# A change to a kernel

A Trainium2 kernel in raw Bass for eight cores. Each change is traced through the code before it is run; then its result is given, and at the end why.

## The inputs

From the reference program:

~~~python
D_MODEL = 1024
BATCH = 4
SEQ = 4096
DEPTH = 1
N_META = 16
CONV_WIDTH = D_MODEL
CONV_KERNEL = 31
POOL_WIDTH = D_MODEL
POOL_WINDOWS = (2, 4, 8, 16)
N_POOL_GROUPS = len(POOL_WINDOWS)
POOL_GROUP_DIM = POOL_WIDTH // N_POOL_GROUPS
N_BRANCHES = 2
D_FF = int(math.ceil(8 * D_MODEL / 3 / 256) * 256)
D_IN = 2 * CONV_WIDTH + POOL_WIDTH + N_BRANCHES * D_MODEL
RMS_EPS = 1e-6
LN_EPS = 1e-5
kernel_name = "hybrid_conv_pool_gated_encoder_block"
def setup_inputs(seed: int = 0) -> dict:
    key = jax.random.key(seed)
    ks = jax.random.split(key, 24)
    f32 = jnp.float32
    L, D = DEPTH, D_MODEL
    def nrm(k, shape, fan_in):
        return jax.random.normal(k, shape, f32) * (fan_in ** -0.5)
    def gain(k, shape):
        return 1.0 + 0.05 * jax.random.normal(k, shape, f32)
    return {
        "x": jax.random.normal(ks[0], (BATCH, SEQ, D), f32),
        "meta_tokens": jax.random.normal(ks[1], (N_META, D), f32),
        "g_mix": gain(ks[2], (L, D)),
        "w_in": nrm(ks[3], (L, D, D_IN), D),
        "b_gate": 0.02 * jax.random.normal(ks[4], (L, N_BRANCHES * D), f32),
        "w_dw": nrm(ks[5], (L, CONV_KERNEL, CONV_WIDTH), CONV_KERNEL),
        "b_dw": 0.02 * jax.random.normal(ks[6], (L, CONV_WIDTH), f32),
        "ln_g": gain(ks[7], (L, CONV_WIDTH)),
        "ln_b": 0.02 * jax.random.normal(ks[8], (L, CONV_WIDTH), f32),
        "w_conv_out": nrm(ks[9], (L, CONV_WIDTH, D), CONV_WIDTH),
        "w_pool": nrm(ks[10], (L, N_POOL_GROUPS, POOL_GROUP_DIM, POOL_GROUP_DIM), POOL_GROUP_DIM),
        "pool_scale": gain(ks[11], (L, POOL_WIDTH)),
        "w_pool_out": nrm(ks[12], (L, POOL_WIDTH, D), POOL_WIDTH),
        "w_o": nrm(ks[13], (L, D, D), D),
        "g_ffn": gain(ks[14], (L, D)),
        "w_ffn_gate": nrm(ks[15], (L, D, D_FF), D),
        "w_ffn_up": nrm(ks[16], (L, D, D_FF), D),
        "w_ffn_down": nrm(ks[17], (L, D_FF, D), D_FF),
        "g_final": gain(ks[18], (D,)),
    }
~~~

## The kernel

This version passes the check below.

~~~python
import numpy as np
import ml_dtypes
import concourse.bass as bass
import concourse.mybir as mybir
from concourse.bass_utils import run_bass_kernel_spmd
F32 = mybir.dt.float32
BF16 = mybir.dt.bfloat16
ALU = mybir.AluOpType
AF = mybir.ActivationFunctionType
D = 1024
KC = 8
SEQ = 4096
BATCH = 4
NMETA = 16
DFF = 2816
NFC = DFF // 128
NCORES = 8
TOK = 2048
TT = 1024
NT = TOK // TT
NB = TT // 512
HALO = 15
EXT = TT + 2 * HALO + 1
REPW = EXT - 3
EXTP = 1056
XROWS = TOK + 2 * HALO + 2
WINS = (2, 4, 8, 16)
RMS_EPS = 1e-6
LN_EPS = 1e-5
GRAN = 64
PSUM_G0 = 10_000_000
RING = 21
UNIT = 1024
PC_BGA, PC_BGB, PC_BDW, PC_LNG, PC_LNB, PC_PSC = 0, 8, 16, 24, 32, 40
PC_COLS = 48
P1_STEPS = ["v0", "v1", "p6", "v2", "p7", "c0", "v3", "c1", "w3", "p4", "v4", "c2", "p5", "v5", "c3", "w2",
            "p2", "v6", "c4", "v7", "c5", "p3", "w1", "p0", "c6", "w0", "p1", "c7"]
P2_STEPS = ["G0", "G1", "P0", "P1", "G2", "P2", "G3", "Y0.0", "Y1.0", "Y2.0", "Y0.1", "Y1.1", "Y2.1", "P3", "Y3.0", "Y3.1"]
for _c in range(4, KC):
    P2_STEPS += [f"G{_c}", f"P{_c}", f"Y{_c}.0", f"Y{_c}.1"]
START = """L3 I4 A0 B0 T0 I4 L4 A1 E0d W1 B1 T1 I4 L5 A2 E1d W1 B2 T2 A3 E2d B3 G00 T3 L6 A4 E3a W1 B4 H00 T4 L7 A5 E4d W1 B5
V00 G10 T5 C0 A6 E5a W1 B6 H10 G01 T6 A7 E6d W1 B7 V10 H01 T7 A8 E7a V01 B8 G11 H11 T8 W2 E8d G02 H02 V11 V02 R0
G12 H12 V12 S0""".split()
def unit_order():
    names = []
    for st in P1_STEPS:
        c = st[1:]
        if st[0] == "v":
            names += [f"val{c}", f"gate{c}"]
        elif st[0] == "p":
            names.append(f"pool{c}")
        elif st[0] == "c":
            names.append(f"cl{c}")
        elif st[0] == "w":
            names += [f"pr{2 * int(c)}", f"pr{2 * int(c) + 1}"]
    for st in P2_STEPS:
        c = st[1:].split(".")[0]
        if st[0] == "G":
            names += [f"gA{c}", f"gB{c}"]
        elif st[0] == "Y" and f"co{c}" not in names:
            names.append(f"co{c}")
    names += [f"wo{k}" for k in range(KC)]
    for f in range(NFC):
        names += [f"fg{f}", f"fu{f}"]
    names += [f"fd{h}_{t}" for h in range(2) for t in range(NFC // 2)]
    return names
UNITS = unit_order()
NU = len(UNITS)
class Prod:
    def __init__(self, sem, inc):
        self.sem = sem
        self.inc = inc
        self.count = 0
class Rec(Prod):
    def __init__(self, name, sem, is_pe=False):
        super().__init__(sem, 1)
        self.name = name
        self.is_pe = is_pe
        self.ops = []
        self.waited = {}
class Sched:
    def __init__(self, nc):
        self.nc = nc
        self.bases = {}
        self.lw = {}
        self.rd = {}
        self.gcache = {}
    def gran(self, ap):
        name = ap.tensor.name
        if name not in self.bases:
            return ()
        key = (name, ap.offset, tuple(ap.ap), str(ap.dtype))
        g = self.gcache.get(key)
        if g is not None:
            return g
        base = self.bases[name]
        esz = mybir.dt.size(ap.dtype)
        dims = [(int(s), int(c)) for (s, c) in list(ap.ap)[1:]]
        if not dims:
            dims = [(1, 1)]
        ls, lc = dims[-1]
        outer = dims[:-1]
        span = ((lc - 1) * abs(ls) + 1) * esz if ls != 0 else esz
        pitch, parts = int(ap.ap[0][0]), int(ap.ap[0][1])
        p0, free = (int(ap.offset) // pitch, int(ap.offset) % pitch) if pitch > 0 else (0, int(ap.offset))
        groups = range(p0 // 32, (p0 + parts - 1) // 32 + 1)
        offs = [free * esz]
        for (s, c) in outer:
            if s == 0 or c == 1:
                continue
            offs = [o + i * s * esz for o in offs for i in range(c)]
        gs = set()
        for o in offs:
            lo = (base + o)
            hi = lo + span
            gs.update(4 * t + q for t in range(lo // GRAN, (hi - 1) // GRAN + 1) for q in groups)
        g = frozenset(gs)
        self.gcache[key] = g
        return g
    def _deps(self, rg, wg, prod, val):
        deps = {}
        def upd(p, v):
            if deps.get(p, 0) < v:
                deps[p] = v
        lw, rd = self.lw, self.rd
        for g in rg:
            w = lw.get(g)
            if w is not None:
                upd(*w)
        for g in wg:
            w = lw.get(g)
            if w is not None:
                upd(*w)
            r = rd.get(g)
            if r:
                for p, v in r.items():
                    upd(p, v)
        for g in rg:
            r = rd.get(g)
            if r is None:
                rd[g] = {prod: val}
            else:
                r[prod] = val
        for g in wg:
            lw[g] = (prod, val)
            rd[g] = None
        return deps
    def _waits(self, rec, deps):
        for p, v in deps.items():
            if p is rec:
                if rec.is_pe:
                    continue
                assert v <= rec.count, "self-dependency on unsignaled op"
            if rec.waited.get(p, 0) >= v:
                continue
            rec.waited[p] = v
            rec.ops.append(("wait", p.sem, v))
    def _sets(self, reads, writes, xr, xw):
        rg = set(xr)
        for a in reads:
            rg.update(self.gran(a))
        wg = set(xw)
        for a in writes:
            wg.update(self.gran(a))
        return rg, wg
    def op(self, rec, fn, reads, writes, signal=True, xr=(), xw=()):
        rg, wg = self._sets(reads, writes, xr, xw)
        deps = self._deps(rg, wg, rec, rec.count + 1)
        self._waits(rec, deps)
        rec.ops.append(("ins", fn, signal))
        if signal:
            rec.count += 1
    def dma(self, rec, dsem, out_ap, in_ap, xr=(), xw=(), val=None):
        rg, wg = self._sets([in_ap], [out_ap], xr, xw)
        if val is None:
            val = dsem.count + 16
        deps = self._deps(rg, wg, dsem, val)
        self._waits(rec, deps)
        rec.ops.append(("dma", out_ap, in_ap, dsem.sem))
        dsem.count += 16
    def wait_prod(self, rec, prod):
        if prod.count > 0 and rec.waited.get(prod, 0) < prod.count:
            rec.waited[prod] = prod.count
            rec.ops.append(("wait", prod.sem, prod.count))
def replay(e, rec):
    for o in rec.ops:
        if o[0] == "wait":
            e.wait_ge(o[1], o[2])
        elif o[0] == "ins":
            r = o[1](e)
            if o[2]:
                r.then_inc(rec.sem, 1)
        else:
            e.dma_start(out=o[1], in_=o[2]).then_inc(o[3], 16)
def build_nc():
    nc = bass.Bass("TRN2", target_bir_lowering=False)
    S = Sched(nc)
    xe = nc.dram_tensor("xe", [XROWS, D], F32, kind="ExternalInput")
    wst = nc.dram_tensor("wst", [NU, 128, UNIT], F32, kind="ExternalInput")
    wp_d = nc.dram_tensor("wpt", [4, 128, 512], F32, kind="ExternalInput")
    pc_d = nc.dram_tensor("pc", [128, PC_COLS], F32, kind="ExternalInput")
    gb_d = nc.dram_tensor("gb", [128, 3 * D], F32, kind="ExternalInput")
    id_d = nc.dram_tensor("ident", [128, 128], BF16, kind="ExternalInput")
    ic_d = nc.dram_tensor("invc", [128, 32], F32, kind="ExternalInput")
    out_d = nc.dram_tensor("out", [TOK, D], F32, kind="ExternalOutput")
    base0 = (nc.sbuf_base + 63) // 64 * 64
    top = nc.sbuf_top
    def alloc_at(name, shape, dt, off):
        t = nc.alloc_sbuf_tensor_at(name, list(shape), dt, offset=off)
        S.bases[t.name] = off
        return t
    class Area:
        def __init__(self, start, end):
            self.cur = start
            self.end = end
        def get(self, name, shape, dt):
            size = int(np.prod(shape[1:])) * mybir.dt.size(dt)
            off = self.cur
            self.cur += (size + 63) // 64 * 64
            assert self.cur <= self.end, (name, self.cur, self.end)
            return alloc_at(name, shape, dt, off)
    fix = Area(base0, top)
    ring = [fix.get(f"wr{i}", [128, UNIT], BF16) for i in range(RING)]
    wpf = fix.get("wpf", [128, KC, D], BF16)
    uT = fix.get("uT", [128, KC, EXTP], BF16)
    gb = fix.get("gb_s", [128, 3, D], F32)
    pc = fix.get("pc_s", [128, PC_COLS], F32)
    ident = fix.get("ident_s", [128, 128], BF16)
    ones = fix.get("ones_s", [128, 128], F32)
    nhalf = fix.get("nhalf_s", [128, 16], F32)
    hsum = fix.get("hsum", [128, 8, 16], F32)
    lnst = fix.get("lnst", [128, 32], F32)
    invc = fix.get("invc_s", [128, 32], F32)
    NST = 12
    stats = fix.get("stats", [128, NST, 16], F32)
    tmp8 = fix.get("tmp8", [128, 16], F32)
    R0 = fix.cur
    NUB = 4
    ff = Area(R0, top)
    h1 = [ff.get(f"h1_{s}", [128, D], F32) for s in range(8)]
    vT = ff.get("vT", [128, KC, TT], BF16)
    f_start = ff.cur
    fT = ff.get("fT", [128, NFC, TT], BF16)
    f_end = ff.cur
    sgf = [ff.get(f"sgf{i}", [128, 512], F32) for i in range(2)]
    s_end = ff.cur
    xt = [ff.get(f"xt{i}", [128, D], F32) for i in range(3)]
    ub_start = ff.cur
    ub = [ff.get(f"ub{i}", [128, D], BF16) for i in range(NUB)]
    sqj = ff.get("sqj", [128, D], BF16)
    m0 = Area(R0, f_start)
    d_sb = m0.get("d_sb", [128, KC, NB, 512], F32)
    m2T = m0.get("m2T", [128, KC, TT], BF16)
    actT = alloc_at("actT", [128, KC, NB, 1024], BF16, R0)
    m1 = Area(f_start, f_end)
    aT = [m1.get(f"aT{i}", [128, EXTP], BF16) for i in range(3)]
    m1d = Area(ub_start, ub_start + NUB * 2048 + 2048)
    rep = [(m1 if i < 2 else m1d).get(f"rep{i}", [128, 4, EXTP], BF16) for i in range(3)]
    wpt = [m1.get(f"wpt{i}", [128, 512], F32) for i in range(2)]
    wps = [m1.get(f"wps{i}", [128, 512], BF16) for i in range(4)]
    s1 = m1.get("s1", [128, EXTP], F32)
    s2 = m1.get("s2", [128, EXTP], F32)
    psb = m1.get("psb", [128, EXTP], F32)
    m1b = Area(f_end, s_end)
    sg = [m1b.get(f"sg{i}", [128, 512], F32) for i in range(2)]
    m1c = Area(s_end, s_end + 12288)
    acc_s = m1c.get("acc_s", [128, NB, 512], F32)
    acc_q = m1c.get("acc_q", [128, NB, 512], F32)
    sq = [m1c.get(f"sq{i}", [128, 512], F32) for i in range(2)]
    m2 = Area(f_start, s_end)
    mergedT = m2.get("mergedT", [128, KC, TT], BF16)
    m2b = Area(ub_start, ub_start + NUB * 2048)
    sgA = [(m2 if i < 6 else m2b).get(f"sgA{i}", [128, 512], F32) for i in range(8)]
    sgB = [(m2 if i < 6 else m2b).get(f"sgB{i}", [128, 512], F32) for i in range(8)]
    tn = [m2.get(f"tn{i}", [128, 512], F32) for i in range(4)]
    psum = []
    for i in range(8):
        t = nc.alloc_psum_tensor(f"ps{i}", [128, 512], F32)
        S.bases[t.name] = PSUM_G0 * GRAN + i * 2048
        psum.append(t)
    psum_bf = [p.bitcast(BF16) for p in psum]
    bank = [0]
    def nb():
        b = bank[0]
        bank[0] = (b + 1) % 8
        return b
    def sem(name):
        return nc.alloc_semaphore(name)
    PE = Rec("pe", sem("s_pe"), is_pe=True)
    ACT = Rec("act", sem("s_act"))
    DVE = Rec("dve", sem("s_dve"))
    POOL = Rec("pool", sem("s_pool"))
    SP = Rec("sp", sem("s_sp"))
    gb_sem = [Prod(sem(f"d_gb{i}"), 16) for i in range(3)]
    tr_sem = [Prod(sem(f"d_tr{i}"), 16) for i in range(2)]
    wpt_sem = [Prod(sem(f"d_wpt{i}"), 16) for i in range(2)]
    cst = [Prod(sem(f"d_cst{i}"), 16) for i in range(3)]
    ring_sem = [Prod(sem(f"d_wr{i}"), 16) for i in range(RING)]
    xt_sem = [Prod(sem(f"d_xt{i}"), 16) for i in range(3)]
    xh_sem = [Prod(sem(f"d_xh{i}"), 16) for i in range(8)]
    out_sem = [Prod(sem(f"d_out{i}"), 16) for i in range(9)]
    rep_sem = [Prod(sem(f"d_rep{i}"), 16) for i in range(3)]
    def pcc(col, c):
        return pc[:, col + c:col + c + 1]
    seq = [n for i in range(NT) for n in range(NU) if i == 0 or not UNITS[n].startswith("pr")]
    wstate = {"next": 0, "li": 0, "freed": 0, "lead": 8}
    def load_next():
        li = wstate["next"]
        n = seq[li]
        S.dma(POOL, ring_sem[li % RING], ring[li % RING][:], wst.ap()[n])
        wstate["next"] = li + 1
    def prefetch(limit=None):
        end = min(len(seq), wstate["freed"] + RING)
        if limit is not None:
            end = min(end, wstate["next"] + limit)
        while wstate["next"] < end:
            load_next()
    def take(name):
        li = wstate["li"]
        assert UNITS[seq[li]] == name, (UNITS[seq[li]], name)
        assert li < wstate["next"], name
        wstate["li"] = li + 1
        return ring[li % RING]
    def rel(k=1):
        wstate["freed"] += k
        room = wstate["li"] + wstate["lead"] - wstate["next"]
        if room > 0:
            prefetch(min(room, k + 1))
    stat_i = [0]
    def stat_slot():
        i = stat_i[0]
        stat_i[0] = (i + 1) % NST
        return stats[:, i, :]
    def mm(out, lhsT, rhs, start, stop, signal):
        S.op(PE, lambda e: e.matmul(out, lhsT=lhsT, rhs=rhs, start=start, stop=stop),
             [lhsT, rhs], [out], signal=signal)
    def mm8(bk, w, rhs_of, n, cc=0):
        for k in range(KC):
            mm(psum[bk][:, 0:n], w[:, k * 128:(k + 1) * 128], rhs_of(k), k == 0, k == KC - 1, k == KC - 1)
    def rms_rstd(src, n):
        st = stat_slot()
        ms, rs, me = st[0:n, 0:1], st[0:n, 1:2], st[0:n, 2:3]
        S.op(ACT, lambda e: e.activation(out=sqj[0:n, :], in_=src, func=AF.Square, scale=1.0 / 32.0, accum_out=ms),
             [src], [sqj[0:n, :], ms])
        S.op(DVE, lambda e: e.tensor_scalar(out=me, in0=ms, scalar1=RMS_EPS, scalar2=None, op0=ALU.add), [ms], [me])
        S.op(POOL, lambda e: e.tensor_tensor(out=rs, in0=me, in1=nhalf[0:n, 0:1], op=ALU.pow), [me, nhalf[0:n, 0:1]], [rs])
        return rs
    def norm_chain(src, n, gidx, q):
        norm_scale(src, n, gidx, q, rms_rstd(src, n))
    def norm_scale(src, n, gidx, q, rs):
        u = ub[q][0:n, :]
        g_ap = gb[0:n, gidx, :]
        S.op(DVE, lambda e: e.scalar_tensor_tensor(out=u, in0=src, scalar=rs, in1=g_ap, op0=ALU.mult, op1=ALU.mult),
             [src, rs, g_ap], [u])
    def transpose_mm(n, q):
        b = nb()
        pb = psum_bf[b]
        idn = ident[0:n, 0:n]
        for k in range(KC):
            o = pb[:, k * 128:k * 128 + n]
            i_ = ub[q][0:n, k * 128:(k + 1) * 128]
            S.op(PE, lambda e, o=o, i_=i_: e.transpose(out=o, in_=i_, identity=idn), [i_, idn], [o],
                 signal=(k == KC - 1))
        return b
    def transpose_evict(n, dstT, col0, b, eng=None):
        pb = psum_bf[b]
        src3 = pb[:].rearrange("p (k c) -> p k c", k=KC)[:, :, 0:n]
        dst3 = dstT[:, :, col0:col0 + n]
        if eng is DVE:
            S.op(DVE, lambda e: e.tensor_copy(out=dst3, in_=src3), [src3], [dst3])
        else:
            S.op(ACT, lambda e: e.activation(out=dst3, in_=src3, func=AF.Copy), [src3], [dst3])
    def xbar_transpose(rec, dsem, out_ap, in_ap):
        rg, wg = S._sets([in_ap], [out_ap], (), ())
        S._waits(rec, S._deps(rg, wg, dsem, dsem.count + 16))
        dsem.count += 16
        rec.ops.append(("ins", lambda e: e.dma_start_transpose(out_ap, in_ap).then_inc(dsem.sem, 16), False))
    def norm_transpose(n, dstT, col0, q, eng=None):
        transpose_evict(n, dstT, col0, transpose_mm(n, q), eng)
    SUBS = [(r, min(128, EXT - r)) for r in range(0, EXT, 128)]
    xbuf = {}
    def s0_load(i, idx):
        r, n = SUBS[idx]
        row0 = i * TT + r
        if i == 0 and idx < 8:
            buf, sm = h1[idx], xh_sem[idx]
        else:
            buf, sm = xt[idx % 3], xt_sem[idx % 3]
        xbuf[(i, idx)] = buf
        n = (n + 15) // 16 * 16
        S.dma(SP, sm, buf[0:n, :], xe.ap()[row0:row0 + n, :])
    def s0_chain(i, idx):
        r, n = SUBS[idx]
        n = (n + 15) // 16 * 16
        norm_chain(xbuf[(i, idx)][0:n, :], n, 0, idx % NUB)
    def s0_transpose(i, idx):
        r, n = SUBS[idx]
        n = (n + 15) // 16 * 16
        xbar_transpose(SP, tr_sem[idx % 2], uT[:, :, r:r + n], ub[idx % NUB][0:n, :])
    COLS = [(0, 352), (352, 352), (704, 351)]
    vg_w = {}
    def half_mm(c, bi, w):
        if c not in vg_w:
            vg_w[c] = (take(f"val{c}"), take(f"gate{c}"))
        c0, n = COLS[bi]
        bk = nb()
        mm8(bk, vg_w[c][w], lambda k: uT[:, k, c0:c0 + n], n)
        return bk
    def vg_mm(c, bi):
        if bi == 0:
            vg_w.pop(c, None)
        bg = half_mm(c, bi, 1)
        return half_mm(c, bi, 0), bg
    def vg_evict(c, bi, banks):
        bv, bg = banks
        c0, n = COLS[bi]
        sgo = sg[bi % 2][:, 0:n]
        pgi, pvi = psum[bg][:, 0:n], psum[bv][:, 0:n]
        ao = aT[c % 3][:, c0:c0 + n]
        S.op(ACT, lambda e: e.activation(out=sgo, in_=pgi, func=AF.Tanh, scale=0.5), [pgi], [sgo])
        S.op(DVE, lambda e: e.scalar_tensor_tensor(out=ao, in0=sgo, scalar=1.0, in1=pvi, op0=ALU.add, op1=ALU.mult),
             [pvi, sgo], [ao])
    def vg_block(c, bi):
        vg_evict(c, bi, vg_mm(c, bi))
    def im2col(c):
        st = c % 3
        tot = rep_sem[st].count + 16 * 16
        for s_ in range(4):
            for j in range(4):
                o = rep[st][32 * s_:32 * s_ + 32, j, 0:REPW]
                i_ = aT[c % 3][32 * j:32 * j + 32, s_:s_ + REPW]
                S.dma(SP, rep_sem[st], o, i_, val=tot)
    def vg_done(c):
        rel(2)
        im2col(c)
    def conv(c):
        st = c % 3
        bia = pcc(PC_BDW, c)
        cl = take(f"cl{c}")
        for b in range(NB):
            bc = nb()
            for q in range(8):
                for j in range(4):
                    o = psum[bc][32 * j:32 * j + 32, :]
                    lt = cl[:, (j * 8 + q) * 32:(j * 8 + q + 1) * 32]
                    r_ = rep[st][:, j, b * 512 + 4 * q:b * 512 + 4 * q + 512]
                    S.op(PE, lambda e, o=o, lt=lt, r_=r_, q=q, j=j: e.matmul(
                        o, lhsT=lt, rhs=r_, start=(q == 0), stop=(q == 7), tile_position=(0, 32 * j)),
                        [lt, r_], [o], signal=(q == 7 and j == 3))
            dso, pci = d_sb[:, c, b, :], psum[bc][:]
            S.op(ACT, lambda e, dso=dso, pci=pci: e.activation(out=dso, in_=pci, func=AF.Identity, bias=bia, scale=0.5),
                 [pci, bia], [dso])
            sqo = acc_q[:, b, :] if c == 0 else sq[b][:]
            S.op(ACT, lambda e, dso=dso, sqo=sqo: e.activation(out=sqo, in_=dso, func=AF.Square), [dso], [sqo])
            if c > 0:
                a_s, a_q = acc_s[:, b, :], acc_q[:, b, :]
                p_s = d_sb[:, 0, b, :] if c == 1 else a_s
                S.op(DVE, lambda e, a_s=a_s, p_s=p_s, dso=dso: e.tensor_tensor(out=a_s, in0=p_s, in1=dso, op=ALU.add),
                     [p_s, dso], [a_s])
                S.op(DVE, lambda e, a_q=a_q, sqo=sqo: e.tensor_tensor(out=a_q, in0=a_q, in1=sqo, op=ALU.add),
                     [a_q, sqo], [a_q])
        rel(1)
    def poolcols(i, c):
        wp = take(f"pool{c}")
        for (c0, n) in COLS:
            bp = nb()
            mm8(bp, wp, lambda k: uT[:, k, c0:c0 + n], n)
            po, pi_ = psb[:, c0:c0 + n], psum[bp][:, 0:n]
            S.op(ACT, lambda e, po=po, pi_=pi_: e.activation(out=po, in_=pi_, func=AF.Copy), [pi_], [po])
        rel(1)
        g = c // 2
        w = WINS[g]
        srcb, width = psb, EXT
        step, tgl = 1, 0
        while step < w:
            dstb = (s1, s2)[tgl]
            nw = width - step
            a0, a1, do = srcb[:, 0:nw], srcb[:, step:step + nw], dstb[:, 0:nw]
            S.op(DVE, lambda e, do=do, a0=a0, a1=a1: e.tensor_tensor(out=do, in0=a0, in1=a1, op=ALU.add), [a0, a1], [do])
            srcb, width = dstb, nw
            step *= 2
            tgl ^= 1
        off = HALO - w // 2
        Sw, pm = srcb[:, off:off + TT], psb[:, HALO:HALO + TT]
        mo = m2T[:, c, :]
        S.op(DVE, lambda e: e.scalar_tensor_tensor(out=mo, in0=Sw, scalar=1.0 / w, in1=pm, op0=ALU.mult, op1=ALU.subtract),
             [Sw, pm], [mo])
        if i == NT - 1:
            Sw8 = srcb[:, off + TT - 8:off + TT]
            ic8 = invc[:, g * 8:(g + 1) * 8]
            p8 = psb[:, HALO + TT - 8:HALO + TT]
            t8 = tmp8[:, 0:8]
            mo8 = m2T[:, c, TT - 8:TT]
            S.op(DVE, lambda e: e.tensor_tensor(out=t8, in0=Sw8, in1=ic8, op=ALU.mult), [Sw8, ic8], [t8])
            S.op(DVE, lambda e: e.tensor_tensor(out=mo8, in0=t8, in1=p8, op=ALU.subtract), [t8, p8], [mo8])
    def wp_load(g):
        S.dma(SP, wpt_sem[g % 2], wpt[g % 2][:], wp_d.ap()[g])
    def wp_scale(g):
        for k in range(2):
            so, si, sc = wps[g][:, k * 256:(k + 1) * 256], wpt[g % 2][:, k * 256:(k + 1) * 256], pcc(PC_PSC, 2 * g + k)
            S.op(DVE, lambda e, so=so, si=si, sc=sc: e.tensor_scalar(out=so, in0=si, scalar1=sc, scalar2=None, op0=ALU.mult),
                 [si, sc], [so])
    def wpool(g):
        rows = [take(f"pr{2 * g + k}") for k in range(2)]
        for cc in range(2):
            for h in range(2):
                bw = nb()
                for k in range(2):
                    mm(psum[bw][:], wps[g][:, k * 256 + cc * 128:k * 256 + cc * 128 + 128],
                       rows[k][:, h * 512:(h + 1) * 512], k == 0, k == 1, k == 1)
                wo_, wi = wpf[:, 2 * g + cc, h * 512:(h + 1) * 512], psum[bw][:]
                S.op(ACT, lambda e, wo_=wo_, wi=wi: e.activation(out=wo_, in_=wi, func=AF.Copy), [wi], [wo_])
        rel(2)
    def ln_sums(b):
        bk = nb()
        for w, acc in ((0, acc_s), (1, acc_q)):
            for j in range(4):
                o = psum[bk][:, w * 4 + j:w * 4 + j + 1]
                mm(o, acc[:, b, j * 128:j * 128 + 128], ones[:, 0:1], True, True, w == 1 and j == 3)
        mean4, msq4, rstd4 = (lnst[:, b * 16 + 4 * k:b * 16 + 4 * k + 4] for k in range(3))
        ps4, pq4 = psum[bk][:, 0:4], psum[bk][:, 4:8]
        S.op(DVE, lambda e: e.tensor_scalar(out=mean4, in0=ps4, scalar1=1.0 / D, scalar2=None, op0=ALU.mult), [ps4], [mean4])
        S.op(DVE, lambda e: e.tensor_tensor(out=msq4, in0=mean4, in1=mean4, op=ALU.mult), [mean4], [msq4])
        S.op(DVE, lambda e: e.scalar_tensor_tensor(out=msq4, in0=pq4, scalar=1.0 / D, in1=msq4, op0=ALU.mult, op1=ALU.subtract),
             [pq4, msq4], [msq4])
        S.op(DVE, lambda e: e.tensor_scalar(out=msq4, in0=msq4, scalar1=LN_EPS, scalar2=None, op0=ALU.add), [msq4], [msq4])
        S.op(POOL, lambda e: e.tensor_tensor(out=rstd4, in0=msq4, in1=nhalf[:, 0:4], op=ALU.pow), [msq4, nhalf[:]], [rstd4])
    def ln_spread(b, w):
        src = lnst[:, b * 16 + 8 * w:b * 16 + 8 * w + 4]
        dg = tn[w * 2 + b][:]
        o3 = dg.rearrange("p (j t) -> p j t", j=4)
        i0 = ident[:].unsqueeze(1).to_broadcast([128, 4, 128])
        i1 = src.unsqueeze(2).to_broadcast([128, 4, 128])
        S.op(DVE, lambda e: e.tensor_tensor(out=o3, in0=i0, in1=i1, op=ALU.mult), [ident[:], src], [dg])
    def ln_bcast(b, w):
        bm = nb()
        dg = tn[w * 2 + b][:]
        mm(psum[bm][:], ones[:], dg, True, True, True)
        dst, pmi = (acc_s, acc_q)[w][:, b, :], psum[bm][:]
        S.op(ACT, lambda e: e.activation(out=dst, in_=pmi, func=AF.Copy), [pmi], [dst])
    ti = [0]
    lnq = []
    def ln_chunk(c, b):
        mean, rstd = acc_s[:, b, :], acc_q[:, b, :]
        t = tn[ti[0] % 4][:]
        ti[0] += 1
        dso, ao = d_sb[:, c, b, :], actT[:, c, b, 0:512]
        lg, lb = pcc(PC_LNG, c), pcc(PC_LNB, c)
        S.op(DVE, lambda e: e.tensor_tensor(out=t, in0=dso, in1=mean, op=ALU.subtract), [dso, mean], [t])
        S.op(DVE, lambda e: e.tensor_tensor(out=t, in0=t, in1=rstd, op=ALU.mult), [t, rstd], [t])
        S.op(ACT, lambda e: e.activation(out=ao, in_=t, func=AF.Silu, bias=lb, scale=lg), [t, lg, lb], [ao])
    def ln_step():
        if lnq:
            c, b = lnq.pop(0)
            ln_chunk(c, b)
    ln_plan = {
        (0, 0): (lambda: ln_sums(0),),
        (0, 1): (lambda: ln_sums(1),),
        (0, 2): (lambda: ln_spread(0, 0), lambda: ln_spread(0, 1)),
        (0, 3): (lambda: ln_bcast(0, 0), lambda: ln_spread(1, 0), lambda: ln_spread(1, 1)),
        (1, 0): (lambda: ln_bcast(0, 1), lambda: lnq.extend((k, 0) for k in range(KC))),
        (1, 1): (lambda: ln_bcast(1, 0),),
        (1, 2): (lambda: ln_bcast(1, 1), lambda: lnq.extend((k, 1) for k in range(KC))),
    }
    def gates(c):
        wa, wb = take(f"gA{c}"), take(f"gB{c}")
        g = 0
        for b in range(NB):
            c0 = HALO + b * 512
            for w, dst, col in ((wa, sgA, PC_BGA), (wb, sgB, PC_BGB)):
                bk = nb()
                mm8(bk, w, lambda k: uT[:, k, c0:c0 + 512], 512)
                o, p_, bia = dst[(c % 4) * 2 + b][:], psum[bk][:], pcc(col, c)
                S.op(ACT, lambda e, o=o, p_=p_, bia=bia: e.activation(out=o, in_=p_, func=AF.Tanh, bias=bia, scale=0.5),
                     [p_, bia], [o])
                for fn in ln_plan.get((c, g), ()):
                    fn()
                ln_step()
                g += 1
        rel(2)
    def pool_out(c):
        for b in range(NB):
            bk = nb()
            for k in range(KC):
                mm(psum[bk][:], wpf[:, k, c * 128:(c + 1) * 128], m2T[:, k, b * 512:(b + 1) * 512], k == 0, k == KC - 1, k == KC - 1)
            t, p_ = sgB[(c % 4) * 2 + b][:], psum[bk][:]
            S.op(DVE, lambda e, t=t, p_=p_: e.scalar_tensor_tensor(out=t, in0=t, scalar=1.0, in1=p_, op0=ALU.add, op1=ALU.mult),
                 [p_, t], [t])
            ln_step()
    co_w = {}
    def conv_out(c, b):
        if b == 0:
            co_w[c] = take(f"co{c}")
        w = co_w[c]
        bk = nb()
        mm8(bk, w, lambda k: actT[:, k, b, 0:512], 512)
        ta, tb, p_ = sgA[(c % 4) * 2 + b][:], sgB[(c % 4) * 2 + b][:], psum[bk][:]
        mo = mergedT[:, c, b * 512:(b + 1) * 512]
        S.op(DVE, lambda e: e.scalar_tensor_tensor(out=ta, in0=ta, scalar=1.0, in1=p_, op0=ALU.add, op1=ALU.mult), [ta, p_], [ta])
        S.op(DVE, lambda e: e.tensor_tensor(out=mo, in0=ta, in1=tb, op=ALU.add), [ta, tb], [mo])
        ln_step()
    def xres_load(i, s):
        r0 = i * TT + HALO + s * 128
        S.dma(SP, xt_sem[s % 3], xt[s % 3][:], xe.ap()[r0:r0 + 128, :])
    def wo_tile(i, s, wos):
        for h in range(2):
            bo = nb()
            for k in range(KC):
                mm(psum[bo][:], mergedT[:, k, s * 128:(s + 1) * 128], wos[k][:, h * 512:(h + 1) * 512],
                   k == 0, k == KC - 1, k == KC - 1 or (h == 1 and s == 7))
            ho, xi, poi = h1[s][:, h * 512:(h + 1) * 512], xt[s % 3][:, h * 512:(h + 1) * 512], psum[bo][:]
            S.op(DVE, lambda e, ho=ho, xi=xi, poi=poi: e.scalar_tensor_tensor(out=ho, in0=poi, scalar=0.5, in1=xi,
                                                                              op0=ALU.mult, op1=ALU.add), [poi, xi], [ho])
        if s + 3 < 8:
            xres_load(i, s + 3)
    ff_w = {}
    fi = [0]
    def ffn(f, b):
        if b == 0:
            ff_w[f] = (take(f"fg{f}"), take(f"fu{f}"))
        wg, wu = ff_w[f]
        bg, bu = nb(), nb()
        mm8(bg, wg, lambda k: vT[:, k, b * 512:(b + 1) * 512], 512)
        mm8(bu, wu, lambda k: vT[:, k, b * 512:(b + 1) * 512], 512)
        so, pgi, pui = sgf[fi[0] % 2][:], psum[bg][:], psum[bu][:]
        fi[0] += 1
        fo = fT[:, f, b * 512:(b + 1) * 512]
        S.op(ACT, lambda e: e.activation(out=so, in_=pgi, func=AF.Silu), [pgi], [so])
        S.op(DVE, lambda e: e.tensor_tensor(out=fo, in0=pui, in1=so, op=ALU.mult), [pui, so], [fo])
        if b == NB - 1:
            rel(2)
    def down(i, h):
        wd = []
        for s in range(8):
            bd = nb()
            for jf in range(NFC):
                t, j = jf // 2, jf % 2
                if s == 0 and j == 0:
                    wd.append(take(f"fd{h}_{t}"))
                last_use = s == 7 and j == 1
                mm(psum[bd][:], fT[:, jf, s * 128:(s + 1) * 128], wd[t][:, j * 512:(j + 1) * 512],
                   jf == 0, jf == NFC - 1, jf == NFC - 1 or last_use)
                if last_use and h == 0:
                    rel(1)
            ho, pdi = h1[s][:, h * 512:(h + 1) * 512], psum[bd][:]
            S.op(DVE, lambda e, ho=ho, pdi=pdi: e.tensor_tensor(out=ho, in0=pdi, in1=ho, op=ALU.add), [pdi, ho], [ho])
            sh = hsum[:, s, h:h + 1]
            S.op(ACT, lambda e, ho=ho, sh=sh: e.activation(out=sqj[:, 0:512], in_=ho, func=AF.Square, scale=1.0 / 32.0,
                                                           accum_out=sh), [ho], [sqj[:, 0:512], sh])
            if h == 1:
                st = stat_slot()
                me, rs = st[:, 0:1], st[:, 1:2]
                s0_, s1_ = hsum[:, s, 0:1], hsum[:, s, 1:2]
                S.op(DVE, lambda e, me=me, s0_=s0_, s1_=s1_: e.scalar_tensor_tensor(
                    out=me, in0=s0_, scalar=RMS_EPS, in1=s1_, op0=ALU.add, op1=ALU.add), [s0_, s1_], [me])
                S.op(POOL, lambda e, me=me, rs=rs: e.tensor_tensor(out=rs, in0=me, in1=nhalf[:, 0:1], op=ALU.pow),
                     [me, nhalf[:, 0:1]], [rs])
                r0 = i * TT + s * 128
                parts = 2 if (s == 7 and i == NT - 1) else 1
                w_ = D // parts
                for p_ in range(parts):
                    hs, gf = h1[s][:, p_ * w_:(p_ + 1) * w_], gb[:, 2, p_ * w_:(p_ + 1) * w_]
                    S.op(DVE, lambda e, hs=hs, rs=rs, gf=gf: e.scalar_tensor_tensor(out=hs, in0=hs, scalar=rs, in1=gf,
                                                                                    op0=ALU.mult, op1=ALU.mult), [hs, rs, gf], [hs])
                    S.dma((ACT, SP)[p_], (out_sem[s], out_sem[8])[p_], out_d.ap()[r0:r0 + 128, p_ * w_:(p_ + 1) * w_], hs)
        if h == 1:
            rel(NFC // 2)
    def run_p1(i, steps):
        for st in steps:
            k = int(st[1:])
            if st[0] == "v":
                for bi in range(3):
                    vg_block(k, bi)
                vg_done(k)
            elif st[0] == "p":
                poolcols(i, k)
            elif st[0] == "c":
                conv(k)
            elif i == 0:
                wpool(k)
    zt = alloc_at("zt", [128, 512], BF16, f_start)
    grow = alloc_at("grow", [1, D], F32, f_start + 1024)
    g_sem = Prod(sem("d_grow"), 16)
    S.dma(SP, g_sem, grow[:], gb_d.ap()[0:1, 0:D])
    s0_load(0, 0)
    S.dma(SP, cst[0], ident[:], id_d.ap())
    s0_load(0, 1)
    s0_load(0, 2)
    s0_load(0, 8)
    S.op(POOL, lambda e: e.memset(zt[:], 0.0), [], [zt[:]])
    S.op(POOL, lambda e: e.memset(nhalf[:], -0.5), [], [nhalf[:]])
    S.op(POOL, lambda e: e.memset(ones[:], 1.0), [], [ones[:]])
    warm_i, warm_o = nhalf[:, 0:1], stats[:, 0, 3:4]
    S.op(ACT, lambda e: e.activation(out=warm_o, in_=warm_i, func=AF.Silu), [warm_i], [warm_o])
    S.wait_prod(POOL, xh_sem[0])
    prefetch(2)
    def idle_mm(k):
        b_ = nb()
        for j in range(k):
            mm(psum[b_][:], zt[:, 0:128], zt[:], True, True, j == k - 1)
    idle_mm(4)
    for h in range(2):
        b_ = nb()
        g_i, g_p, g_o = grow[:, h * 512:(h + 1) * 512], psum[b_][:], gb[:, 0, h * 512:(h + 1) * 512]
        mm(g_p, ones[0:1, :], g_i, True, True, True)
        S.op(DVE, lambda e, g_o=g_o, g_p=g_p: e.tensor_copy(out=g_o, in_=g_p), [g_p], [g_o])
    rs0 = {}
    def row_a(k):
        r, n = SUBS[k]
        rs0[k] = rms_rstd(xbuf[(0, k)][0:n, :], n)
    def row_b(k):
        r, n = SUBS[k]
        norm_scale(xbuf[(0, k)][0:n, :], n, 0, k % NUB, rs0[k])
    tb = {}
    def row_t(k):
        tb[k] = transpose_mm(SUBS[k][1], k % NUB)
    def row_e(k, eng):
        r, n = SUBS[k]
        transpose_evict(n, uT, r, tb[k], eng)
    vb = {}
    for st in START:
        k = int(st[1])
        if st[0] == "L":
            S.wait_prod(SP, xh_sem[k - 3])
            s0_load(0, k)
        elif st[0] == "C":
            S.dma(SP, cst[1], pc[:], pc_d.ap())
            wp_load(3)
            wp_load(2)
        elif st[0] == "S":
            wp_scale(3)
            wp_scale(2)
            wp_load(1)
            wp_load(0)
        elif st[0] == "W":
            prefetch(k)
        elif st[0] == "G":
            vb[st] = half_mm(k, int(st[2]), 1)
        elif st[0] == "H":
            vb[st] = half_mm(k, int(st[2]), 0)
        elif st[0] == "V":
            vg_evict(k, int(st[2]), (vb["H" + st[1:]], vb["G" + st[1:]]))
        elif st[0] == "I":
            idle_mm(int(st[1:]))
        elif st[0] == "R":
            im2col(k)
        elif st[0] == "E":
            row_e(k, DVE if st[2] == "d" else ACT)
        else:
            {"A": row_a, "B": row_b, "T": row_t}[st[0]](k)
    for i in range(NT):
        if i == 0:
            rel(2)
            im2col(1)
            rel(2)
        else:
            run_p1(i, P1_STEPS[:2])
        for st in P1_STEPS[2:]:
            run_p1(i, [st])
            if i == 0 and st == "c0":
                wp_scale(1)
                wp_scale(0)
            if i == 0 and st == "c3":
                wstate["lead"] = RING
        if i == 0:
            S.dma(SP, cst[2], invc[:], ic_d.ap())
            S.dma(SP, gb_sem[1], gb[:, 1, :], gb_d.ap()[:, D:2 * D])
            S.dma(SP, gb_sem[2], gb[:, 2, :], gb_d.ap()[:, 2 * D:3 * D])
        if i == 0:
            hb = pc[:, PC_BGA:PC_BGA + 16]
            S.op(DVE, lambda e: e.tensor_scalar(out=hb, in0=hb, scalar1=0.5, scalar2=None, op0=ALU.mult), [hb], [hb])
        for st in P2_STEPS:
            c = int(st[1])
            if st[0] == "G":
                gates(c)
            elif st[0] == "P":
                pool_out(c)
            else:
                conv_out(c, int(st[3]))
                if st[3] == "1":
                    rel(1)
            if st == "Y2.1":
                for s in range(3):
                    xres_load(i, s)
        assert not lnq
        wos = [take(f"wo{k}") for k in range(KC)]
        prs = None
        for s in range(8):
            wo_tile(i, s, wos)
            if s >= 1:
                norm_scale(h1[s - 1][:], 128, 1, (s - 1) % NUB, prs)
            prs = rms_rstd(h1[s][:], 128)
            if s >= 2:
                norm_transpose(128, vT, (s - 2) * 128, (s - 2) % NUB)
        norm_scale(h1[7][:], 128, 1, 7 % NUB, prs)
        rel(8)
        ffn(0, 0)
        norm_transpose(128, vT, 6 * 128, 6 % NUB)
        ffn(1, 0)
        norm_transpose(128, vT, 7 * 128, 7 % NUB)
        ffn(2, 0)
        ffn(0, 1)
        ffn(1, 1)
        ffn(2, 1)
        nxt = i + 1 < NT
        if nxt:
            s0_load(i + 1, 0)
            s0_load(i + 1, 1)
            s0_load(i + 1, 2)
            s0_chain(i + 1, 0)
        for f in range(3, NFC):
            ffn(f, 0)
            ffn(f, 1)
            idx = (f - 3) // 2
            if nxt and f % 2 == 0 and idx < 9:
                if idx + 1 < 9:
                    s0_chain(i + 1, idx + 1)
                s0_transpose(i + 1, idx)
                if idx + 3 < 9:
                    s0_load(i + 1, idx + 3)
        down(i, 0)
        down(i, 1)
    for q in range(9):
        S.wait_prod(ACT, out_sem[q])
    with nc.Block() as block:
        @block.tensor
        def _(e):
            replay(e, PE)
        @block.scalar
        def _(e):
            replay(e, ACT)
        @block.vector
        def _(e):
            replay(e, DVE)
        @block.gpsimd
        def _(e):
            replay(e, POOL)
        @block.sync
        def _(e):
            replay(e, SP)
    return nc
def _weight_units(inputs):
    f32 = np.float32
    def sl(w, c0):
        return np.asarray(w, f32)[0][:, c0:c0 + 128].reshape(KC, 128, 128).transpose(1, 0, 2).reshape(128, UNIT)
    where = {"val": ("w_in", 0), "gate": ("w_in", D), "pool": ("w_in", 2 * D), "gA": ("w_in", 3 * D), "gB": ("w_in", 4 * D),
             "co": ("w_conv_out", 0), "fg": ("w_ffn_gate", 0), "fu": ("w_ffn_up", 0)}
    wst = np.zeros((NU, 128, UNIT), f32)
    wdw = np.asarray(inputs["w_dw"], f32)[0]
    wpad = np.concatenate([wdw, np.zeros((1, D), f32)], 0).reshape(8, 4, KC, 4, 32)
    for n, name in enumerate(UNITS):
        key = name.rstrip("0123456789")
        if name.startswith("fd"):
            h, t = (int(v) for v in name[2:].split("_"))
            rows = np.asarray(inputs["w_ffn_down"], f32)[0][256 * t:256 * t + 256, 512 * h:512 * h + 512]
            wst[n] = rows.reshape(2, 128, 512).transpose(1, 0, 2).reshape(128, UNIT)
            continue
        idx = int(name[len(key):])
        if key == "cl":
            blk = wpad[:, :, idx]
            for s_ in range(4):
                for ch in range(32):
                    wst[n].reshape(128, 4, 8, 32)[32 * s_ + ch, :, :, ch] = blk[:, s_, :, ch].T
        elif key == "pr":
            wst[n] = np.asarray(inputs["w_pool_out"], f32)[0][128 * idx:128 * idx + 128]
        elif key == "wo":
            wst[n] = np.asarray(inputs["w_o"], f32)[0][128 * idx:128 * idx + 128]
        else:
            w, c0 = where[key]
            wst[n] = sl(inputs[w], c0 + 128 * idx)
    return wst
def _host_inputs(inputs):
    f32 = np.float32
    x = np.asarray(inputs["x"], f32)
    meta = np.asarray(inputs["meta_tokens"], f32)
    def fm(v):
        return np.ascontiguousarray(np.asarray(v, f32).reshape(KC, 128).T)
    pc = np.zeros((128, PC_COLS), f32)
    bg = np.asarray(inputs["b_gate"], f32)[0]
    pc[:, PC_BGA:PC_BGA + 8] = fm(bg[:D])
    pc[:, PC_BGB:PC_BGB + 8] = fm(bg[D:])
    pc[:, PC_BDW:PC_BDW + 8] = fm(inputs["b_dw"][0])
    pc[:, PC_LNG:PC_LNG + 8] = fm(inputs["ln_g"][0])
    pc[:, PC_LNB:PC_LNB + 8] = fm(inputs["ln_b"][0])
    pc[:, PC_PSC:PC_PSC + 8] = fm(inputs["pool_scale"][0])
    gb = np.stack([np.asarray(inputs["g_mix"], f32)[0], np.asarray(inputs["g_ffn"], f32)[0],
                   np.asarray(inputs["g_final"], f32)], 0).reshape(1, 3 * D)
    gb = np.ascontiguousarray(np.broadcast_to(gb, (128, 3 * D)))
    ident = np.eye(128, dtype=ml_dtypes.bfloat16)
    T = SEQ + NMETA
    wpt = np.asarray(inputs["w_pool"], f32)[0].transpose(0, 2, 1).reshape(4, 2, 128, 256).transpose(0, 2, 1, 3).reshape(4, 128, 512)
    shared = {"wst": _weight_units(inputs), "wpt": np.ascontiguousarray(wpt), "pc": pc, "gb": gb, "ident": ident,}
    maps = []
    for core in range(NCORES):
        b, half = core // 2, core % 2
        xe = np.zeros((XROWS, D), f32)
        if half == 0:
            xe[0:HALO] = meta[NMETA - HALO:NMETA]
            xe[HALO:] = x[b, 0:TOK + HALO + 2]
        else:
            xe[0:HALO + TOK] = x[b, TOK - HALO:SEQ]
        invc = np.zeros((128, 32), f32)
        for g, w in enumerate(WINS):
            left = w // 2
            right = w - 1 - left
            for jj in range(8):
                if half == 0:
                    cnt = w
                else:
                    t = T - 8 + jj
                    cnt = min(t + right + 1, T) - max(t - left, 0)
                invc[:, g * 8 + jj] = 1.0 / cnt
        m = dict(shared)
        m["xe"] = xe
        m["invc"] = invc
        maps.append(m)
    return maps
_NC_CACHE = {}
def kernel(**inputs):
    maps = _host_inputs(inputs)
    if "nc" not in _NC_CACHE:
        _NC_CACHE["nc"] = build_nc()
    nc = _NC_CACHE["nc"]
    res = run_bass_kernel_spmd(nc, maps, core_ids=list(range(NCORES)))
    out = np.empty((BATCH, SEQ, D), np.float32)
    for core in range(NCORES):
        b, half = core // 2, core % 2
        out[b, half * TOK:(half + 1) * TOK] = res.results[core]["out"]
    return out
~~~

## The check

Each version is built for the chip and then run in the instruction-level simulator with its race detector on. The run must end, and the outputs must be finite and agree with the reference within bounds. A version can fail by a data race, a semaphore race, a deadlock, NaN or inf, wrong values, a read of memory that it has not written, or a refusal by the build. The simulator fills memory that was never written with NaN and refuses most reads of bytes that still belong to an earlier tile.

## Change 1, to the kernel above

~~~diff
--- before.py
+++ after.py
@@ -38,8 +38,8 @@
 P2_STEPS = ["G0", "G1", "P0", "P1", "G2", "P2", "G3", "Y0.0", "Y1.0", "Y2.0", "Y0.1", "Y1.1", "Y2.1", "P3", "Y3.0", "Y3.1"]
 for _c in range(4, KC):
     P2_STEPS += [f"G{_c}", f"P{_c}", f"Y{_c}.0", f"Y{_c}.1"]
-START = """L3 I4 A0 B0 T0 I4 L4 A1 E0d W1 B1 T1 I4 L5 A2 E1d W1 B2 T2 A3 E2d B3 G00 T3 L6 A4 E3a W1 B4 H00 T4 L7 A5 E4d W1 B5
-V00 G10 T5 C0 A6 E5a W1 B6 H10 G01 T6 A7 E6d W1 B7 V10 H01 T7 A8 E7a V01 B8 G11 H11 T8 W2 E8d G02 H02 V11 V02 R0
+START = """L3 B0 T0 I4 L4 A1 E0d B1 T1 I4 L5 A2 E1d B2 T2 A3 E2d B3 G00 T3 L6 A4 E3a W1 B4 H00 T4 L7 A5 E4d W1 B5
+V00 T5 C0 A6 E5a B6 G01 T6 A7 E6d W1 B7 H01 T7 A8 E7a V01 W1 B8 G10 T8 W2 H10 E8d G02 H02 V10 G11 H11 V02 R0 V11
 G12 H12 V12 S0""".split()
 def unit_order():
     names = []
@@ -323,6 +323,8 @@
         return ring[li % RING]
     def rel(k=1):
         wstate["freed"] += k
+        if wstate["lead"] < RING:
+            S._waits(POOL, {PE: PE.count})
         room = wstate["li"] + wstate["lead"] - wstate["next"]
         if room > 0:
             prefetch(min(room, k + 1))
@@ -613,6 +615,8 @@
                                                                               op0=ALU.mult, op1=ALU.add), [poi, xi], [ho])
         if s + 3 < 8:
             xres_load(i, s + 3)
+    def v_transpose(s):
+        xbar_transpose(SP, tr_sem[s % 2], vT[:, :, s * 128:(s + 1) * 128], ub[s % NUB][:])
     ff_w = {}
     fi = [0]
     def ffn(f, b):
@@ -698,12 +702,6 @@
         b_ = nb()
         for j in range(k):
             mm(psum[b_][:], zt[:, 0:128], zt[:], True, True, j == k - 1)
-    idle_mm(4)
-    for h in range(2):
-        b_ = nb()
-        g_i, g_p, g_o = grow[:, h * 512:(h + 1) * 512], psum[b_][:], gb[:, 0, h * 512:(h + 1) * 512]
-        mm(g_p, ones[0:1, :], g_i, True, True, True)
-        S.op(DVE, lambda e, g_o=g_o, g_p=g_p: e.tensor_copy(out=g_o, in_=g_p), [g_p], [g_o])
     rs0 = {}
     def row_a(k):
         r, n = SUBS[k]
@@ -717,6 +715,18 @@
     def row_e(k, eng):
         r, n = SUBS[k]
         transpose_evict(n, uT, r, tb[k], eng)
+    idle_mm(2)
+    gbp = []
+    for h in range(2):
+        b_ = nb()
+        g_i, g_p = grow[:, h * 512:(h + 1) * 512], psum[b_][:]
+        mm(g_p, ones[0:1, :], g_i, True, True, True)
+        gbp.append(g_p)
+    for h in range(2):
+        g_p, g_o = gbp[h], gb[:, 0, h * 512:(h + 1) * 512]
+        S.op(DVE, lambda e, g_o=g_o, g_p=g_p: e.tensor_copy(out=g_o, in_=g_p), [g_p], [g_o])
+        if h == 0:
+            row_a(0)
     vb = {}
     for st in START:
         k = int(st[1])
@@ -790,14 +800,13 @@
             if s >= 1:
                 norm_scale(h1[s - 1][:], 128, 1, (s - 1) % NUB, prs)
             prs = rms_rstd(h1[s][:], 128)
-            if s >= 2:
-                norm_transpose(128, vT, (s - 2) * 128, (s - 2) % NUB)
+            if s >= 1:
+                v_transpose(s - 1)
         norm_scale(h1[7][:], 128, 1, 7 % NUB, prs)
+        v_transpose(7)
         rel(8)
         ffn(0, 0)
-        norm_transpose(128, vT, 6 * 128, 6 % NUB)
         ffn(1, 0)
-        norm_transpose(128, vT, 7 * 128, 7 % NUB)
         ffn(2, 0)
         ffn(0, 1)
         ffn(1, 1)
~~~

### Trace

1. The hunks in order.
- `START`: drops `A0` and the first `I4`, moves the `W` steps, and moves `G10 H10 V10 G11 H11 V11` later. It touches ring slots, PSUM banks, `sg`, `aT[0..1]` and `rep[0]`.
- `rel`: adds a POOL wait on `s_pe` at `PE.count` while `lead < RING`.
- `v_transpose`: a DMA transpose on SP from `ub[s % 4]` into `vT[:, :, s*128:(s+1)*128]`, on `tr_sem[s % 2]`.
- The `gb[:, 0]` broadcast moves below `row_e`, `idle_mm(4)` becomes `idle_mm(2)`, and `row_a(0)` goes between the two copies.
- Wo loop: `v_transpose(s-1)` and `v_transpose(7)` replace the eight `norm_transpose` calls.

2. Are ring units loaded before `take`? `prefetch(2)` sets next = 2. `G00` takes li 0 and 1, both below 2. `W1` stands after `E3a`, `E4d`, `E6d` and `V01`, giving next = 6, and `W2` gives 8. `G10` follows the fourth `W1` and takes li 2 and 3, below 6. The old string had six `W1` and one `W2`, ending at 10. After `START`, with li = 4 and lead = 8, the first `rel(2)` has room 4 + 8 − 8 = 4 and loads 3 (next 11). The second has room 1 (next 12). The old path reached 12 as well, so `v2` finds units 5 and 6 and later counts coincide.

3. Is a PSUM bank reused before its eviction? `idle_mm(2)` takes bank 0, the broadcast banks 1 and 2. Then T0=3, I4=4, T1=5, I4=6, T2=7, G00=0, T3=1, H00=2, T4=3. `V00` reads banks 0 and 2. Next T5=4, G01=5, T6=6, H01=7, T7=0, and `V01` reads 5 and 7. G10=1, T8=2, H10=3, `E8d` reads 2, G02=4, H02=5, `V10` reads 1 and 3. G11=6, H11=7, `V02` reads 4 and 5, `V11` reads 6 and 7, G12=0, H12=1, `V12`. Every reader is recorded before the next writer of its bank, and `_deps` gives that writer a wait on the reader.

4. Are `uT` columns written in time? Block 0 (columns 0–351) needs E0–E2, recorded before `G00` and `G10`. Block 1 (352–703) needs up to E5: `E5a` precedes `G01`. Block 2 (704–1054) needs E8: `E8d` precedes `G02`. `R0` follows `V00`, `V01` and `V02`, and `im2col(1)` follows `V10`, `V11` and `V12`. `sg[0]` serves V10, V02 and V12 in turn with tracked waits.

5. The moved broadcast. `row_a(0)` reads `h1[0]`, loaded by `s0_load(0, 0)`, and `nhalf`, set by the memset above, and it defines `rs0[0]` for `B0`. `B0` reads both halves of `gb[:, 0]`, and both copies are recorded before `START`. The two copies read banks 1 and 2 on DVE only, while ACT touches SBUF.

6. Can the new POOL wait deadlock? `_waits(POOL, {PE: PE.count})` names a count reached by matmuls already recorded. Those depend only on operations recorded earlier, including POOL loads ahead of the wait in POOL's list. It delays loads and forms no cycle.

7. Operands of `v_transpose`. Source `ub[q][:]` is [128, 1024] bf16, the destination is SBUF [128, 8, 128] bf16, and the issuer is SP. The Trainium skill, DMA: Bandwidth & Descriptors, asks for HWDGE, an SBUF destination, a 2-byte dtype, a partition count that is a multiple of 16 and 32-byte alignment. Offsets are s·256 bytes with a 2048-byte chunk step from a 64-byte-aligned base. All are met. The same page warns of two transpose streams in flight together; `s0_transpose` and `v_transpose` both issue from SP and form one stream.

8. `vT` aliases `m2T`: `h1` fills R0 to R0+32768, as `d_sb` does, and both `vT` and `m2T` start there. The write waits on the last `pool_out` matmul readers through `rd`, and those groups end in a signalled matmul.

9. Is `tr_sem` safe with two DMAs on one semaphore? `xbar_transpose` records the value `dsem.count + 16` and waits only on granule dependencies. Tile 0: `tr_sem[0]` carries transposes 0, 2, 4, 6 at values 16, 32, 48, 64, and `tr_sem[1]` carries 1, 3, 5, 7 likewise. The DMA page warns that with two DMAs in flight on one semaphore, the later one's early engine completions can fill the count of the earlier one. So each issue must be ordered after its predecessor's completion.

10. Waits before each issue, for `tr_sem[0]`.
- Transpose 0 (s = 1) waits on DVE `norm_scale(h1[0])`.
- Transpose 2 (s = 3) waits on `norm_scale(h1[2])` into `ub[2]`. Its `vT` granules differ from those of transpose 0. No PE, DVE or SP wait on `tr_sem[0]` is recorded up to here, so it can be issued while transpose 0 is in flight.
- At s = 5, `norm_scale(h1[4][:], 128, 1, 0, prs)` overwrites `ub[0]`, whose reader is `(tr_sem[0], 16)`. DVE emits `wait_ge(tr_sem[0], 16)`.
- By then transpose 2 has been issued at s = 3 with no order against transpose 0. The value 16 can be made of increments from both DMAs.

11. Does a chain through `xt_sem` close this? `xres_load(i, 3)` is issued on SP at s = 0, before transpose 0; the load of s = 1 is recorded inside `wo_tile`, also before it. The load of s = 2, row tile 5, comes after transpose 0, and DVE waits on it only at s = 5, after transpose 2 was issued. The DMA page also states that completion is not FIFO per issuing engine. The gap stays open.

12. The existing `s0_transpose` differs: its calls on one semaphore are four `f` steps apart, yet this trace does not need them. The later trips of the new code repeat the gap: `norm_scale(h1[5])` waits `tr_sem[1] >= 16` with transposes 1 and 3 unordered. At s = 7 `norm_scale(h1[6])` waits `tr_sem[0] >= 32`; transpose 4 was issued after transpose 0 only, not after 2. `ffn(0, 0)` reads columns 0–511 and waits for 32 on both semaphores while transposes up to 7 are issued. The removed `norm_transpose` calls used the PE and ACT counters, which carried none of this ambiguity.

13. Weighing. Steps 2 to 8 close without a fault. The first fault met is the DVE wait `tr_sem[0] >= 16` at s = 5 of tile 0, which increments of transposes 0 and 2 can both meet, and the missing order is in the program on every schedule. Its consequence, `ub[0]` overwritten or `vT` read early, is a data race that comes second. Doubt remains because `s0_transpose` alternates the same two semaphores without an explicit wait, and the wider spacing there is not shown to be what keeps it clean. The forecast is a semaphore race.

Verdict before the run: it fails with a semaphore race (chance of passing: 38 in 100).

### Result

The version failed with a semaphore race.

~~~text
SemaphoreRace: PE (I-2293) waits for semaphore $108 d_tr0 >= 32, which can be met by SP (I-10598) (incremented it to 16), SP (I-10608) (incremented it to 32) and also by SP (I-10598) (incremented it to 16), SP (I-10616) (incremented it to 48): on hardware the wait may pass after either.
~~~

## Trying a fix

Steps 9, 10 and 12 found it: `d_tr0` carries transposes 0, 2 and 4 in `v_transpose`, likely I-10598, I-10608 and I-10616. PE's wait for 32 counts the first two, but the third can replace the second. Each `ub` slot needs its own semaphore, in `s0_transpose` too.

~~~diff
--- before.py
+++ after.py
@@ -293,5 +293,5 @@
     SP = Rec("sp", sem("s_sp"))
     gb_sem = [Prod(sem(f"d_gb{i}"), 16) for i in range(3)]
-    tr_sem = [Prod(sem(f"d_tr{i}"), 16) for i in range(2)]
+    tr_sem = [Prod(sem(f"d_tr{i}"), 16) for i in range(NUB)]
     wpt_sem = [Prod(sem(f"d_wpt{i}"), 16) for i in range(2)]
     cst = [Prod(sem(f"d_cst{i}"), 16) for i in range(3)]
@@ -399,5 +399,5 @@
         r, n = SUBS[idx]
         n = (n + 15) // 16 * 16
-        xbar_transpose(SP, tr_sem[idx % 2], uT[:, :, r:r + n], ub[idx % NUB][0:n, :])
+        xbar_transpose(SP, tr_sem[idx % NUB], uT[:, :, r:r + n], ub[idx % NUB][0:n, :])
     COLS = [(0, 352), (352, 352), (704, 351)]
     vg_w = {}
@@ -617,5 +617,5 @@
             xres_load(i, s + 3)
     def v_transpose(s):
-        xbar_transpose(SP, tr_sem[s % 2], vT[:, :, s * 128:(s + 1) * 128], ub[s % NUB][:])
+        xbar_transpose(SP, tr_sem[s % NUB], vT[:, :, s * 128:(s + 1) * 128], ub[s % NUB][:])
     ff_w = {}
     fi = [0]
~~~

A slot's next transpose waits for the DVE write of `ub`, which waits for that slot's previous transpose. Between tiles, `rep[2]` covers all four slots and its loads wait too. Every later increment therefore follows the counted ones. Two more semaphores bring the listed total to 62, below the 256 on the core, of which some are reserved. The remaining risk is a second fault that the race hid, such as in the reordered `START`; the trace found none there, so a pass is likely. Chance of passing: 84 in 100.

The patched version passed the check.

The pass confirms that a semaphore per `ub` slot removes the reported race; it was not run on a chip. The patch cures the fault for two more semaphores and keeps the transposes in flight together. "Each `ub` slot needs its own semaphore, in `s0_transpose` too" claims too much: the first kernel passed with `idx % 2` there. The `s0_transpose` line was not tested alone, so its need is not proven.

## Why change 1 failed

The rule is in the Trainium skill, DMA: Bandwidth & Descriptors: two DMAs in flight on one semaphore can fill each other's count. A chip could be harmed, since PE could read `vT` columns 256–383 before they land.

Before the change, `norm_transpose` filled `vT` and only `s0_transpose` used `tr_sem`. Its waits were likely protected by the loads that follow its early transposes on SP.

The trace in hindsight. The trace found the shared count but ranked the wrong wait first; step 9 held the page's warning and step 12 the reported PE wait.

- Step 9, "each issue must be ordered after its predecessor's completion", is too strict. An increment that a wait does not count is also safe when it is ordered after that wait, and a wait that is itself ordered after its counted DMAs is safe too.

- Step 11, "The gap stays open", is likely false: DVE awaits load 5 (128 partitions, 16 engines, issued after transpose 0) inside `wo_tile`, before `tr_sem[0] >= 16`. By the DMA page an increment lands after its engine's earlier writes, so that load's full count covers transpose 0.
- Step 10, "increments from both DMAs", and step 13, "The first fault met is the DVE wait", fall with it.
- Step 12, "repeat the gap", likely falls too: loads 6 and 7 cover the waits of `norm_scale(h1[5])` and `norm_scale(h1[6])` likewise. The wait `tr_sem[1] >= 32` of `norm_scale(h1[7])` is uncovered in the failing version (the run did not reach a verdict on it).

The patched version does not lean on loads: the DVE write of each `ub` slot stands between the slot's transposes.

To carry over. When a change adds DMAs that rotate over fewer semaphores than can be in flight, list every waiter with its value and check, engine by engine, whether the DMAs that the wait counts are already known complete there, or whether every DMA on that semaphore that it does not count is ordered after the wait or after the counted DMAs. A full count of a later 16-engine DMA from the same queue likely covers only the engines ordered after that count.
